# A change to a kernel

A Trainium2 kernel in raw Bass. Each change is traced through the code before it is run; then its result is given, and at the end why.

## The inputs

From the reference program:

~~~python
D_MODEL = 1024
BATCH = 1
SEQ = 256
DEPTH = 2
GRID_W = 64
NA_HEADS = 8
NA_HEAD_DIM = 64
NA_WIDTH = NA_HEADS * NA_HEAD_DIM
NA_ROWS = 8
NA_COLS = 16
Q_BLOCK_COLS = 16
KEY_BAND_COLS = Q_BLOCK_COLS + NA_COLS
N_COL_BLOCKS = GRID_W // Q_BLOCK_COLS
F_GROUPS = 4
F_GROUP_DIM = 128
F_WIDTH = F_GROUPS * F_GROUP_DIM
IN_COLS = 3 * NA_WIDTH + F_WIDTH + 2 * D_MODEL
D_FF = 2816
RMS_EPS = 1e-6
D_MIX = D_MODEL
N_MIXERS = 4
D_GROUP = D_MIX // N_MIXERS
MLA_HEADS = 4
MLA_Q_RANK = D_MODEL // 4
MLA_KV_RANK = D_MODEL // 8
MLA_NOPE = 64
MLA_ROPE = 32
MLA_V = D_GROUP // MLA_HEADS
ROPE_THETA = 10000.0
CONV_WIDTH = 3
CONV_CH = D_GROUP
POOL_WINDOWS = (2, 4, 8, 16)
POOL_GROUPS = len(POOL_WINDOWS)
POOL_CH = D_GROUP // POOL_GROUPS
SWA_HEADS = 4
SWA_KV_HEADS = 2
SWA_HEAD_DIM = D_GROUP // SWA_HEADS
SWA_WINDOW = 128
BLOCK = 128
D_FF_2 = -(-8 * D_MODEL // (3 * 256)) * 256
D_IN = sum(IN_SPLITS)
_drawn_inputs = setup_inputs
def setup_inputs(seed=0):
    out = dict(first_inputs(seed))
    for name, value in second_inputs(seed + 1).items():
        if name != "x":
            out[name + "_2"] = value
    return out
def setup_inputs(seed=0):
    import zlib
    import numpy as np
    out = dict(_drawn_inputs(seed))
    spreads = {}
    factors = {}
    for name, (base, spread) in spreads.items():
        noise = np.random.default_rng([zlib.crc32(name.encode()), seed]).standard_normal(out[name].shape)
        drawn = base * np.exp(spread * noise) if base else spread * noise
        out[name] = __import__('jax').numpy.asarray(drawn.astype(out[name].dtype))
    for name, factor in factors.items():
        out[name] = (out[name] * factor).astype(out[name].dtype)
    return out
~~~

## The kernel

This version passes the check below. Parts that the changes do not touch are left out, as marked.

~~~python
from contextlib import ExitStack
import numpy as np
import concourse.bass as bass
from concourse import mybir
F32 = mybir.dt.float32
F32R = mybir.dt.float32r
ACT = mybir.ActivationFunctionType
ALU = mybir.AluOpType
AX = mybir.AxisListType
P = 128
D = 1024
T = 256
TT = T // P
# ... lines 14 to 23 left out
GRID_W, NA_H, NA_D, NA_COLS = 64, 8, 64, 16
GRID_H = T // GRID_W
RPB_R, RPB_C = 15, 31
NA_SCALE = NA_D ** -0.5
# ... lines 28 to 31 left out
MLA_H, NOPE, ROPE, MLA_V = 4, 64, 32, 64
# ... lines 33 to 37 left out
PC = 64
# ... lines 39 to 60 left out
        at = CA_DFT_T + odd * T
# ... lines 62 to 70 left out
def second_constants():
# ... lines 72 to 88 left out
    for g, w in enumerate(WINDOWS):
        band = ((s <= t) & (s > t - w)) / np.minimum(t + 1, w) - (s == t)
        at = CB_POOL + g * 3 * P
# ... lines 92 to 94 left out
    for n, m in enumerate([t == s + 2, t == s + 1, t == s, t + P == s + 2, t + P == s + 1]):
        out[:, CB_CONV + n * P:CB_CONV + (n + 1) * P] = m
    return out
class Signals:
    def __init__(self, sem):
# ... lines 100 to 106 left out
        self.gate_bias_landed = sem("gate_bias_landed")
        self.small_landed = sem("small_landed")
        self.ident_zero = sem("ident_zero")
        self.ident_ready = sem("ident_ready")
        self.half_ready = sem("half_ready")
        self.bias_masked = sem("bias_masked")
        self.w_hi_ready = sem("w_hi_ready")
        self.w_lo_ready = sem("w_lo_ready")
        self.unit_done = sem("unit_done")
        self.x_written0 = sem("x_written0")
        self.x_written1 = sem("x_written1")
        self.sq_ready = sem("sq_ready")
        self.ms_ready = sem("ms_ready")
        self.rstd_ready = sem("rstd_ready")
        self.xn_ready0 = sem("xn_ready0")
        self.xn_ready1 = sem("xn_ready1")
        self.tr_done = sem("tr_done")
        self.xT_hi_ready = sem("xT_hi_ready")
        self.xT_lo_ready = sem("xT_lo_ready")
        self.ffn_t0_done = sem("ffn_t0_done")
        self.ffn_sum_done = sem("ffn_sum_done")
        self.silu_ready = sem("silu_ready")
        self.act_ready = sem("act_ready")
        self.actT_tr = sem("actT_tr")
        self.actT_hi = sem("actT_hi")
        self.actT_lo = sem("actT_lo")
        self.mixa_t0_done = sem("mixa_t0_done")
        self.qk_sb = sem("qk_sb")
        self.qkT_tr = sem("qkT_tr")
        self.qkT_sb = sem("qkT_sb")
        self.v_sb = sem("v_sb")
# ... lines 138 to 143 stand in the diff
        self.na_exp = sem("na_exp")
        self.naPT_done = sem("naPT_done")
        self.naPT_sb = sem("naPT_sb")
        self.na_o_done = sem("na_o_done")
        self.na_rinv = sem("na_rinv")
        self.na_o_sb = sem("na_o_sb")
        self.oT_tr = sem("oT_tr")
        self.oT_hi = sem("oT_hi")
        self.oT_lo = sem("oT_lo")
        self.uf_diff = sem("uf_diff")
        self.uf_sum = sem("uf_sum")
        self.dft1_done = sem("dft1_done")
        self.dft1_sb = sem("dft1_sb")
        self.dft2_done = sem("dft2_done")
        self.fT_hi = sem("fT_hi")
        self.fT_lo = sem("fT_lo")
        self.mix_f_ready = sem("mix_f_ready")
        self.mix_na_ready = sem("mix_na_ready")
        self.mixb_t0_done = sem("mixb_t0_done")
        self.c_sb = sem("c_sb")
        self.c_sq = sem("c_sq")
        self.c_ms = sem("c_ms")
        self.c_rstd = sem("c_rstd")
        self.cn_ready = sem("cn_ready")
        self.cT_tr = sem("cT_tr")
        self.cT_hi = sem("cT_hi")
        self.cT_lo = sem("cT_lo")
        self.sw_sb = sem("sw_sb")
        self.swqT_tr = sem("swqT_tr")
        self.swqT_sb = sem("swqT_sb")
        self.swkT_tr = sem("swkT_tr")
# ... lines 175 to 220 left out
def build(nc, a, out):
    with ExitStack() as ctx:
# ... lines 223 to 233 left out
        x = sb("x", [P, TT, D])
        xn = sb("xn", [P, TT, D])
        xTh = sb("xTh", [P, KC, T], F32R)
        xTl = sb("xTl", [P, KC, T], F32R)
        bTh = sb("bTh", [P, 8, T], F32R)
        bTl = sb("bTl", [P, 8, T], F32R)
        gain_a = sb("gain_a", [P, D])
        gain_m = sb("gain_m", [P, D])
        gain_f = sb("gain_f", [P, D])
        ident = sb("ident", [P, P])
        neghalf = sb("neghalf", [P, 8])
        eps = sb("eps", [P, 8])
        warm = sb("warm", [P, 1])
        ss = sb("ss", [P, TT])
        ms = sb("ms", [P, TT])
        rstd = sb("rstd", [P, TT])
        consts_a = sb("consts_a", [P, CA_COLS])
        shared = sb("shared", [P, TT * NA_H * T])
        bias = shared[:, :].rearrange("p (t h k) -> p t h k", t=TT, h=NA_H)
        consts_b = shared
        work = sb("work", [P, 13 * 1024])
        def area(at, *shape):
            n = int(np.prod(shape))
            v = work[:, at:at + n]
            if len(shape) == 2:
                v = v.rearrange("p (a b) -> p a b", a=shape[0])
            if len(shape) == 3:
                v = v.rearrange("p (a b c) -> p a b c", a=shape[0], b=shape[1])
            return v
        sg, act = area(12288, TT, FB), area(12800, TT, FB)
        squared = area(12288, D)
        gate = area(0, TT, 2 * D)
# ... lines 266 to 272 stand in the diff
        oTh, oTl, fTh, fTl = bTh[:, 0:4, :], bTl[:, 0:4, :], bTh[:, 4:8, :], bTl[:, 4:8, :]
        na_neg = sb("na_neg", [P, 8, 2])
        na_sum = sb("na_sum", [P, TT, NA_H])
        na_inv = sb("na_inv", [P, TT, NA_H])
        y = xn
        conv_pool_in, sw_nat = area(0, TT, BANK), area(1024, TT, BANK)
        c_nat = area(2048, TT, C_COLS)
        z = area(2048, TT, GD)
        small = area(2880, QR + KVR + CONV_W * GD + GD + SW_H)
        kvg_at, convw_at = QR, QR + KVR
        pscale_at = convw_at + CONV_W * GD
        sink_at = pscale_at + GD
        mqT, mkT = area(4352, MLA_H, T), area(5376, MLA_H, T)
        sqT = area(6400, SW_H, T)
        mP, mPT, sP, sPT = (area(7424 + i * BANK, BANK) for i in range(4))
        skT = area(9472, SW_KV, T)
        mq, mk = area(9984, TT, MLA_H * MLA_D), area(10752, TT, MLA_H * MLA_D)
        zw = area(9984, TT, CONV_W, GD)
        mv = area(11520, TT, MLA_H * MLA_V)
        ropeA, ropeB = area(12032, TT, MLA_H, ROPE), area(12288, TT, MLA_H, ROPE)
        group_squared = area(12032, 2, GD)
        krA, krB = area(12544, TT, ROPE), area(12608, TT, ROPE)
        out_gate = area(12672, TT, GD)
        cTh, cTl = bTh[:, 0:3, :], bTl[:, 0:3, :]
        plTh, plTl = bTh[:, 4:8, :], bTl[:, 4:8, :]
        c_ss, c_m, c_r = sb("c_ss", [P, TT, 2]), sb("c_m", [P, TT, 2]), sb("c_r", [P, TT, 2])
        m_neg, m_sum, m_inv = sb("m_neg", [P, 3, 4]), sb("m_sum", [P, TT, 4]), sb("m_inv", [P, TT, 4])
        s_max, s_neg, s_arg, s_snk = (sb(n, [P, 3, 4]) for n in ("s_max", "s_neg", "s_arg", "s_snk"))
        s_sum, s_den, s_inv = (sb(n, [P, TT, 4]) for n in ("s_sum", "s_den", "s_inv"))
        g_ss, g_m, g_r = (sb(n, [P, 2, TT * 2]) for n in ("g_ss", "g_m", "g_r"))
        pg = [[psum(f"pg{i}{t}") for t in range(TT)] for i in range(2)]
        acc = [psum(f"acc{i}") for i in range(4)]
# ... lines 305 to 311 left out
        def tok(t):
            return slice(t * P, (t + 1) * P)
# ... lines 314 to 330 left out
        def _(sp):
            def dram(t, offset, *dims):
                return bass.AP(tensor=a[t].tensor, offset=offset, ap=[list(d) for d in dims])
            def load(slot, rnd, pieces):
                sp.wait_ge(s.w_lo_ready, unit(slot, rnd) + 1)
                assert len(pieces) == 2
                for dst, src in pieces:
                    sp.dma_start(dst, src).then_inc(raw_landed[slot], 16)
            def rows(name, offset, pitch, slot, at, k, n):
                dst = raw[:, slot, at:at + k * n].rearrange("p (k n) -> p k n", k=k)
                return dst, dram(name, offset, (pitch, P), (pitch * P, k), (1, n))
            def broadcast(dst, name, offset, n, sem):
                sp.dma_start(dst, dram(name, offset, (0, P), (1, n))).then_inc(sem, 16)
            def block_units(name, l, pitch, width, col, n, first, rnd):
                for half in range(2):
                    i = first + half
                    at = l * (D * pitch) + half * (4 * P * pitch) + col
                    load(i % SLOTS, rnd + i // SLOTS,
                         [rows(name, at + 2 * u * P * pitch, pitch, i % SLOTS, 2 * u * n, 2, n) for u in range(2)])
            def ffn(w_in, w_out, l, rnd, breaks=((0, None),)):
                def gate_up(slots, rnds, j):
                    for half in range(2):
                        at = l * (D * 2 * F) + half * (4 * P * 2 * F) + j * FB
                        dst = raw[:, slots[half], :].rearrange("p (k n) -> p k n", k=4)
                        load(slots[half], rnds[half],
                             [(dst[:, :, u * FB:(u + 1) * FB], dram(w_in, at + u * F, (2 * F, P), (2 * F * P, 4), (1, FB)))
                              for u in range(2)])
                def down(slot, r, j):
                    at = l * (F * D) + j * (FB * D)
                    load(slot, r, [rows(w_out, at + k * P * D, D, slot, k * D, 1, D) for k in range(2)])
# ... lines 361 to 368 left out
            with sp.Fori(0, DEPTH) as l:
# ... lines 370 to 380 left out
                def attention_bias():
                    sp.wait_ge(s.rpb_spread, LOADED * NA_DR)
                    for t in range(TT):
                        for r in range(2):
# ... lines 385 to 388 left out
                            sp.dma_start(bias[GRID_W * r:GRID_W * (r + 1), t, :, :], src).then_inc(s.bias_landed, 16)
                ffn("ffn1_w_in", "ffn1_w_out", l, r1, ((0, gain), (2, gains), (4, gate_biases), (6, attention_bias)))
                rm, _, _ = mixa_stage(l)
                for b, col in enumerate((0, 512, 1024, 1536, 2048, 2560, 3072, 3584)):
                    block_units("mix_w_in", l, A_IN, 0, col, BANK, 2 * b, rm)
                for i, name in ((16, "f_w_out"), (17, "f_w_out"), (18, "na_w_out"), (19, "na_w_out")):
                    n = i % 2
                    load(i % SLOTS, rm + i // SLOTS,
                         [rows(name, l * (BANK * D) + 2 * u * P * D + n * BANK, D, i % SLOTS, 2 * u * BANK, 2, BANK)
# ... lines 398 to 404 left out
            with sp.Fori(0, DEPTH) as l:
# ... lines 406 to 417 left out
                load(4 % SLOTS, rm + 1, [rows("w_uq_2", l * (QR * nq) + k * P * nq, nq, 1, k * nq, 1, nq) for k in range(2)])
                load(5 % SLOTS, rm + 1, [rows("w_ukv_2", l * (KVR * BANK) + u * 256, BANK, 2, u * 256, 1, 256) for u in range(2)])
# ... lines 420 to 426 left out
                for i in range(4):
                    slot, at = (11 + i) % SLOTS, (2 * l + 1 - i // 2) * (4 * P * D) + (i % 2) * BANK
                    load(slot, rm + (11 + i) // SLOTS,
                         [rows("w_o_2", at + 2 * u * P * D, D, slot, 2 * u * BANK, 2, BANK) for u in range(2)])
# ... lines 431 to 435 left out
            for slot in range(2):
                sp.wait_ge(s.w_lo_ready, unit(slot, last_round) + 4)
                sp.sem_inc(raw_landed[slot], 32)
            for t in range(TT):
                sp.wait_ge(s.final_done, t + 1)
                sp.dma_start(out[0, tok(t), :], xn[:, t, :]).then_inc(s.out_stored, 16)
            sp.wait_ge(s.out_stored, 16 * TT)
        @block.gpsimd
        def _(pool):
            pool.memset(ident[:, :], 0.0).then_inc(s.ident_zero, 1)
            pool.memset(eps[:, :], EPS)
            pool.memset(neghalf[:, :], -0.5).then_inc(s.half_ready, 1)
            pool.wait_ge(s.ident_zero, 1)
            pool.affine_select(out=ident[:, :], in_=ident[:, :], compare_op=ALU.not_equal, fill=1.0, base=0,
                               pattern=[[-1, P]], channel_multiplier=1).then_inc(s.ident_ready, 1)
            pool.wait_ge(s.half_ready, 1)
            def rsqrt(mean, sums, result, n, ready, ms_sem, out_sem, count):
                pool.wait_ge(ready, count)
                pool.tensor_tensor(sums, mean, eps[:, 0:n], ALU.add).then_inc(ms_sem, 1)
                pool.wait_ge(ms_sem, count)
                pool.tensor_tensor(result, sums, neghalf[:, 0:n], ALU.pow).then_inc(out_sem, 1)
            def norm(n):
                for t in range(TT):
                    rsqrt(ss[:, t:t + 1], ms[:, t:t + 1], rstd[:, t:t + 1], 1, s.sq_ready, s.ms_ready, s.rstd_ready,
                          2 * n + t + 1)
            def spread_table():
                with nc.allow_non_contiguous_dma(reason="rows of 64 keys"):
                    for dr in range(NA_DR):
                        src = bass.AP(tensor=a["na_rpb"].tensor, offset=(dr + 8 - GRID_H) * RPB_C + RPB_C // 2,
                                      ap=[[RPB_R * RPB_C, DEPTH * NA_H], [-1, GRID_W], [1, GRID_W]])
                        pool.dma_start(spread[:, :, dr * GRID_W:(dr + 1) * GRID_W].rearrange("q h k -> h q k"), src)\
                            .then_inc(s.rpb_spread, LOADED)
            pool.wait_ge(raw_landed[1], 2 * LOADED)
            spread_table()
            with pool.Fori(0, DEPTH) as l:
                norm(3 * l)
                pool.wait_ge(s.bias_landed, 64 * l + 64)
                pool.wait_ge(s.consts_a_landed, 16 * l + 16)
                for t in range(TT):
# ... lines 475 to 480 stand in the diff
                pool.tensor_tensor(uf_parts[0], uf[:, 0, :], uf[:, 1, :], ALU.add).then_inc(s.uf_sum, 1)
                norm(3 * l + 2)
            norm(6)
            with pool.Fori(0, DEPTH) as l:
                norm(7 + 2 * l)
                for t in range(TT):
                    rsqrt(c_ss[:, t, :], c_m[:, t, :], c_r[:, t, :], 2, s.c_sq, s.c_ms, s.c_rstd, 2 * l + t + 1)
                pool.wait_ge(s.consts_b_landed, 16)
                for t in range(TT):
                    kr = c_nat[:, t, QR + KVR:C_COLS]
                    h = ROPE // 2
                    pool.tensor_tensor(krA[:, t, :], kr, rope_table(t, 0), ALU.mult)
                    pool.tensor_tensor(krB[:, t, 0:h], kr[:, h:], rope_table(t, 1)[:, 0:h], ALU.mult)
                    pool.tensor_tensor(krB[:, t, h:], kr[:, 0:h], rope_table(t, 1)[:, h:], ALU.mult).then_inc(s.krot_a, 1)
                    pool.wait_ge(s.krot_a, 2 * l + t + 1)
                    dst = mk[:, t, :].rearrange("p (h c) -> p h c", h=MLA_H)[:, :, NOPE:]
                    pool.tensor_tensor(dst, krA[:, t, :].unsqueeze(1).to_broadcast([P, MLA_H, ROPE]),
                                       krB[:, t, :].unsqueeze(1).to_broadcast([P, MLA_H, ROPE]), ALU.add).then_inc(s.krot_ready, 1)
                pool.wait_ge(s.small_landed, 80 * l + 80)
                for t in range(TT):
                    pool.wait_ge(s.z_ready, 2 * l + t + 1)
                    taps = small[:, convw_at:convw_at + CONV_W * GD].rearrange("p (i c) -> p i c", i=CONV_W)
                    pool.tensor_tensor(zw[:, t, :, :], z[:, t, :].unsqueeze(1).to_broadcast([P, CONV_W, GD]), taps,
                                       ALU.mult).then_inc(s.zw_ready, 1)
                    pool.wait_ge(s.gsq_ready, 8 * l + 4 * t + 4)
                    pool.tensor_tensor(g_m[:, t, :], g_ss[:, t, :], eps[:, 0:4], ALU.add).then_inc(s.gms_ready, 1)
                    pool.wait_ge(s.gms_ready, 2 * l + t + 1)
                    pool.tensor_tensor(g_r[:, t, :], g_m[:, t, :], neghalf[:, 0:4], ALU.pow).then_inc(s.grstd_ready, 1)
                norm(7 + 2 * l + 1)
            norm(11)
        @block.scalar
        def _(act_e):
# ... lines 513 to 525 left out
            def transposed_hi(t, o):
                for b in range(2):
                    act_e.wait_ge(s.tr_done, 4 * o + 2 * t + b + 1)
                    act_e.activation(xTh[:, 4 * b:4 * b + 4, tok(t)], pg[b][t][:, :].rearrange("p (c n) -> p c n", c=4),
# ... lines 530 to 563 left out
            def copy(dst, src, sem, scale=1.0):
                act_e.activation(dst, src, ACT.Copy, scale=scale).then_inc(sem, 1)
            def mixer_a(l):
# ... lines 567 to 569 left out
                    for i in units:
                        refill(i % SLOTS, rnd + i // SLOTS)
                def block_done(b, t):
                    if t == 0:
                        act_e.wait_ge(s.mixa_t0_done, 14 * l + b + 1)
                    else:
                        act_e.wait_ge(s.unit_done, unit(0, rnd) + 2 * b + 1 + 4)
                for b, (dst, sem) in enumerate(((q_nat, s.qk_sb), (k_nat, s.qk_sb), (v_nat, s.v_sb))):
                    for t in range(TT):
                        block_done(b, t)
                        copy(dst[:, t, :], pg[b % 2][t][:, :], sem, rstd[:, t:t + 1])
                        if t == 0:
                            refills(2 * b + 3)
                        elif b < 2:
                            refills(2 * b + 4)
                def probs_T(i):
                    act_e.wait_ge(s.naPT_done, 8 * l + i + 1)
                    copy(probsT[:, i % 2, :], acc[2][:, :], s.naPT_sb)
                def sigmoid(g, t):
                    act_e.wait_ge(s.gate_added, 8 * l + 2 * g + t + 1)
                    part = gate[:, t, g * BANK:(g + 1) * BANK]
                    act_e.activation(part, part, ACT.Sigmoid).then_inc(s.gate_sig, 1)
                for i in range(10):
                    if i < 9:
                        refills(i + 8)
                    if i < 2:
                        block_done(3, i)
                        copy(uf[:, i, :], pg[1][i][:, :], s.uf_sb, rstd[:, i:i + 1])
                    if 1 <= i <= 8:
                        probs_T(i - 1)
                    if i < 8:
# ... lines 601 to 607 stand in the diff
                        last.then_inc(s.na_exp, 1)
                    if i >= 2:
                        g = (i - 2) // 2
                        if i % 2 == 0:
                            act_e.wait_ge(s.dft1_done, 4 * l + g + 1)
                            copy(dft.rearrange("p (c i odd) -> p odd c i", c=2, odd=2),
                                 acc[1][:, :].rearrange("p (odd c i) -> p odd c i", c=2, odd=2), s.dft1_sb)
                        else:
                            act_e.wait_ge(s.dft2_done, 4 * l + g + 1)
                            copy(fTh[:, g, :], acc[1][:, 0:T], s.fT_hi)
                    if i == 8:
                        for g in range(3):
                            for t in range(TT):
                                sigmoid(g, t)
                for t in range(TT):
                    sigmoid(3, t)
                refills(17, 18, 19)
                for t in range(TT):
                    act_e.wait_ge(s.oT_tr, 2 * l + t + 1)
                    copy(oTh[:, :, tok(t)], acc[2 * t][:, :].rearrange("p (c n) -> p c n", c=4), s.oT_hi)
                refills(20, 21)
                transposed_hi(0, o + 1)
                transposed_hi(1, o + 1)
                refills(22, 23, 24)
            def mixer_b(l):
                rnd, r, o = mixb_stage(l)
                begin(rnd, r, o)
                def refills(*units):
                    for i in units:
                        refill(i % SLOTS, rnd + i // SLOTS)
                def done(b, i, t):
# ... lines 639 to 642 left out
                for t in range(TT):
# ... lines 644 to 646 left out
                    act_e.activation(xn[:, t, 0:QR], c_nat[:, t, 0:QR], ACT.Square, scale=QR ** -0.5, accum_out=c_ss[:, t, 0:1])
                    act_e.activation(xn[:, t, QR:QR + KVR], c_nat[:, t, QR:QR + KVR], ACT.Square, scale=KVR ** -0.5,
# ... lines 649 to 654 left out
                for t in range(TT):
                    act_e.wait_ge(s.cT_tr, 2 * l + t + 1)
                    copy(cTh[:, :, tok(t)], acc[t][:, 0:3 * P].rearrange("p (c n) -> p c n", c=3), s.cT_hi)
# ... lines 658 to 665 left out
                for t in range(TT):
                    act_e.wait_ge(s.swqT_tr, 2 * l + t + 1)
                    copy(sqT[0:SW_D, :, tok(t)], acc[2 + t][0:SW_D, :].rearrange("p (h n) -> p h n", h=SW_H), s.swqT_sb)
# ... lines 669 to 673 left out
                def sw_exp(i):
                    n, keys, h0, t = units_b[i]
                    act_e.wait_ge(s.sw_sinkarg, 3 * l + i + 1)
                    for e in range(n):
                        part = sP[:, e * keys:(e + 1) * keys]
                        last = act_e.activation(part, part, ACT.Exp, bias=s_neg[:, i, e:e + 1],
                                                accum_out=s_sum[:, t, h0 + e:h0 + e + 1])
                    last.then_inc(s.sw_exp, 1)
                    act_e.activation(s_snk[:, i, 0:n], s_arg[:, i, 0:n], ACT.Exp).then_inc(s.sw_sinkexp, 1)
                def mla_exp(i):
                    n, keys, h0, t = units_b[i]
                    act_e.wait_ge(s.mla_negmax, 3 * l + i + 1)
                    for e in range(n):
                        part = mP[:, e * keys:(e + 1) * keys]
                        last = act_e.activation(part, part, ACT.Exp, bias=m_neg[:, i, e:e + 1],
                                                accum_out=m_sum[:, t, h0 + e:h0 + e + 1])
                    last.then_inc(s.mla_exp, 1)
# ... lines 691 to 707 left out
                def pair_hi(k, t):
                    half = 1 - k
                    act_e.wait_ge(s.tr_done, 4 * (o + 1) + 2 * k + t + 1)
                    act_e.activation(xTh[:, 4 * half:4 * half + 4, tok(t)], pair_bank(k, t)[:, :].rearrange("p (c n) -> p c n", c=4),
                                     ACT.Copy).then_inc(s.xT_hi_ready, 1)
                in_copy(0)
                for t in range(TT):
                    act_e.wait_ge(s.mlaT_tr, 4 * l + 3 + t)
                    copy(mkT[0:MLA_D, :, tok(t)], pg[1][t][0:MLA_D, :].rearrange("p (h n) -> p h n", h=MLA_H), s.mlaT_k_sb)
# ... lines 717 to 728 left out
                for b in range(2):
                    last = act_e.activation(plTh[0:PC, 2 * b:2 * b + 2, :], pg[0][b][0:PC, :].rearrange("p (g n) -> p g n", g=2), ACT.Copy)
                last.then_inc(s.pooled_hi, 1)
# ... lines 732 to 757 left out
            with act_e.Fori(0, DEPTH) as l:
                for m, (rnd, f, n, o) in enumerate(ffn_stages_a(l)):
# ... lines 760 to 771 left out
        def _(v):
# ... lines 773 to 775 left out
            def operand(n, t, gain, landed, count, half=None):
                v.wait_ge(landed, count)
                for b in range(2) if half is None else (half,):
                    part = slice(b * BANK, (b + 1) * BANK)
                    v.wait_ge(x_written[t], LOADED + 2 * n - (half == 0))
                    v.tensor_tensor(xn[:, t, part], x[:, t, part], gain[:, part], ALU.mult).then_inc(xn_ready[t], 1)
            def transposed_lo(t, o, halves=(0, 1)):
                for b in halves:
                    v.wait_ge(s.xT_hi_ready, 4 * o + 2 * t + b + 1)
                    part = slice(4 * b, 4 * b + 4)
                    v.tensor_tensor(xTl[:, part, tok(t)], pg[b][t][:, :].rearrange("p (c n) -> p c n", c=4),
                                    f32(xTh[:, part, tok(t)]), ALU.subtract).then_inc(s.xT_lo_ready, 1)
# ... lines 788 to 801 left out
            def ffn(rnd, f, n, o, factor, gain=None, next_gain=None):
# ... lines 803 to 810 left out
                def product_lo(j, par):
                    v.wait_ge(s.actT_hi, STEPS * f + j + 1)
                    part = slice(2 * par, 2 * par + 2)
# ... lines 814 to 827 left out
                        v.wait_ge(s.unit_done, unit(2, rnd + STEPS - 1) + 4)
                    else:
                        v.wait_ge(s.ffn_sum_done, 3 * f + 2 * t + n2 + 1)
                    residual(t, n2, acc[2 * t + n2], factor)
                if not next_gain:
                    for t in range(TT):
                        for n2 in range(2):
                            add(t, n2)
                    return
                for n2 in range(2):
                    add(0, n2)
                    operand(n + 1, 0, *next_gain, half=n2)
                add(1, 0)
                operand(n + 1, 1, *next_gain, half=0)
                transposed_lo(0, o + 1, halves=(0,))
                refill(1, rnd + STEPS)
                transposed_lo(0, o + 1, halves=(1,))
                add(1, 1)
                operand(n + 1, 1, *next_gain, half=1)
            def mixer_a(l, next_gain):
                rnd, r, o = mixa_stage(l)
                begin(rnd, r, o, None)
                def refills(*units):
                    for i in units:
                        refill(i % SLOTS, rnd + i // SLOTS)
                def done(b, i, t):
                    if t == 0:
                        v.wait_ge(s.mixa_t0_done, 14 * l + b + 1)
                    else:
                        v.wait_ge(s.unit_done, unit(0, rnd) + i + 4)
                refills(3, 4, 5, 6)
# ... lines 859 to 867 stand in the diff
                def add_gate_bias(g, t):
                    done(4 + g, 2 * (4 + g) + 1, t)
                    part = gate[:, t, g * BANK:(g + 1) * BANK]
# ... lines 871 to 880 stand in the diff
                def normalise(t):
                    v.wait_ge(s.na_exp, 8 * l + 4 * t + 4)
                    v.reciprocal(na_inv[:, t, :], na_sum[:, t, :]).then_inc(s.na_rinv, 1)
                    v.wait_ge(s.na_rinv, 2 * l + t + 1)
                    v.wait_ge(s.na_o_done, 8 * l + 4 * t + 4)
                    v.tensor_tensor(o_nat[:, t, :].rearrange("p (h c) -> p h c", h=NA_H),
                                    acc[3][:, :].rearrange("p (h c) -> p h c", h=NA_H),
                                    na_inv[:, t, :].unsqueeze(2).to_broadcast([P, NA_H, NA_D]), ALU.mult).then_inc(s.na_o_sb, 1)
                for i in range(10):
                    if i == 6:
                        normalise(0)
                    if i < 9:
                        refills(i + 8)
                    if i >= 2:
                        add_gate_bias((i - 2) // 2, i % 2)
                    if i < 8:
                        softmax_max(i)
                    if i >= 2 and i % 2 == 1:
                        g = (i - 2) // 2
                        v.wait_ge(s.fT_hi, 4 * l + g + 1)
                        v.tensor_tensor(fTl[:, g, :], acc[1][:, 0:T], f32(fTh[:, g, :]), ALU.subtract).then_inc(s.fT_lo, 1)
                def mixed(n, t, g):
                    return gate[:, t, g * D + n * BANK:g * D + (n + 1) * BANK]
                def from_fourier(n, t):
                    done(8 + n, 16 + n, t)
                    v.wait_ge(s.gate_sig, 8 * l + 8)
                    v.tensor_tensor(xn[:, t, n * BANK:(n + 1) * BANK], pg[n][t][:, :], mixed(n, t, 1), ALU.mult)\
                        .then_inc(s.mix_f_ready, 1)
                def from_attention(n, t):
                    done(10 + n, 18 + n, t)
                    part = mixed(n, t, 0)
# ... lines 912 to 914 left out
                    full = xn[:, t, n * BANK:(n + 1) * BANK]
# ... lines 916 to 921 left out
                for t in range(TT):
                    v.wait_ge(s.oT_hi, 2 * l + t + 1)
                    v.tensor_tensor(oTl[:, :, tok(t)], acc[2 * t][:, :].rearrange("p (c n) -> p c n", c=4),
                                    f32(oTh[:, :, tok(t)]), ALU.subtract).then_inc(s.oT_lo, 1)
# ... lines 926 to 953 left out
            def mixer_b(l, next_gain):
# ... lines 955 to 967 left out
                for t in range(TT):
                    v.wait_ge(s.c_rstd, 2 * l + t + 1)
                    for i, (c0, c1) in enumerate(((0, QR), (QR, QR + KVR))):
                        last = v.scalar_tensor_tensor(c_nat[:, t, c0:c1], c_nat[:, t, c0:c1], c_r[:, t, i:i + 1], small[:, c0:c1],
                                                      ALU.mult, ALU.mult)
                    last.then_inc(s.cn_ready, 1)
                refills(4)
                for t in range(TT):
                    v.wait_ge(s.cT_hi, 2 * l + t + 1)
                    v.tensor_tensor(cTl[:, :, tok(t)], acc[t][:, 0:3 * P].rearrange("p (c n) -> p c n", c=3),
                                    f32(cTh[:, :, tok(t)]), ALU.subtract).then_inc(s.cT_lo, 1)
                refills(5, 6, 7)
                for t in range(TT):
# ... lines 981 to 983 left out
                    dst = mq[:, t, :].rearrange("p (h c) -> p h c", h=MLA_H)
                    cos = rope_table(t, 0).unsqueeze(1).to_broadcast([P, MLA_H, ROPE])
                    sin = rope_table(t, 1).unsqueeze(1)
                    v.tensor_copy(dst[:, :, 0:NOPE], q4[:, :, 0:NOPE])
# ... lines 988 to 992 left out
                    v.tensor_tensor(dst[:, :, NOPE:], ropeA[:, t, :, :], ropeB[:, t, :, :], ALU.add).then_inc(s.q_sb, 1)
# ... lines 994 to 1006 left out
                def mla_max(i):
# ... lines 1008 to 1010 left out
                    p3 = mP.rearrange("p (e k) -> p e k", e=n)
                    v.scalar_tensor_tensor(p3, acc[0][:, :].rearrange("p (e k) -> p e k", e=n), MLA_D ** -0.5,
                                           mask.unsqueeze(1).to_broadcast([P, n, keys]), ALU.mult, ALU.add).then_inc(s.mla_biased, 1)
                    v.wait_ge(s.mla_biased, 3 * l + i + 1)
                    v.tensor_reduce(m_neg[:, i, 0:n], p3, AX.X, ALU.max, negate=True).then_inc(s.mla_negmax, 1)
                def sw_out(t):
                    for i in ((0,), (1, 2))[t]:
                        n, keys, h0, _ = units_b[i]
                        v.wait_ge(s.sw_sinkexp, 3 * l + i + 1)
                        last = v.tensor_tensor(s_den[:, t, h0:h0 + n], s_sum[:, t, h0:h0 + n], s_snk[:, i, 0:n], ALU.add)
                    last.then_inc(s.sw_den, 1)
# ... lines 1022 to 1041 left out
                def scale_pair(k, t):
                    v.wait_ge(s.grstd_ready, 2 * l + k + 1)
                    for i, g in enumerate(pairs_b[k]):
                        c = slice(g * GD, (g + 1) * GD)
                        last = v.scalar_tensor_tensor(xn[:, t, c], y[:, t, c], g_r[:, k, 2 * t + i:2 * t + i + 1], gain_m[:, c],
                                                      ALU.mult, ALU.mult)
                    last.then_inc(xn_ready[t], 1)
                def pair_lo(k, t):
                    half = 1 - k
                    part = slice(4 * half, 4 * half + 4)
                    v.wait_ge(s.xT_hi_ready, 4 * (o + 1) + 2 * k + t + 1)
                    v.tensor_tensor(xTl[:, part, tok(t)], pair_bank(k, t)[:, :].rearrange("p (c n) -> p c n", c=4),
                                    f32(xTh[:, part, tok(t)]), ALU.subtract).then_inc(s.xT_lo_ready, 1)
                sw_max(0)
                for t, bank in ((0, 0), (1, 2)):
                    v.wait_ge(s.mlaT_tr, 4 * l + t + 1)
                    v.tensor_copy(mqT[0:MLA_D, :, tok(t)], acc[bank][0:MLA_D, :].rearrange("p (h n) -> p h n", h=MLA_H)).then_inc(s.mlaT_q_sb, 1)
# ... lines 1059 to 1067 left out
                for b in range(2):
                    part = slice(2 * b, 2 * b + 2)
                    last = v.tensor_tensor(plTl[0:PC, part, :], pg[0][b][0:PC, :].rearrange("p (g n) -> p g n", g=2),
                                           f32(plTh[0:PC, part, :]), ALU.subtract)
                last.then_inc(s.pooled_lo, 1)
# ... lines 1073 to 1107 left out
            def final(n, count, dst, sems, step):
                v.wait_ge(s.gain_m_landed, count)
                for t in range(TT):
                    v.wait_ge(s.rstd_ready, 2 * n + t + 1)
                    v.scalar_tensor_tensor(dst[:, t, :], x[:, t, :], rstd[:, t:t + 1], gain_m[:, :], ALU.mult, ALU.mult)\
                        .then_inc(sems[t], step)
            v.sem_inc(s.w_lo_ready, SLOTS)
            for t in range(TT):
                v.sem_inc(xn_ready[t], 1)
# ... lines 1117 to 1126 left out
            final(11, 16 * (2 * DEPTH + 2), xn, (s.final_done, s.final_done), 1)
        @block.tensor
        def _(pe):
            def product(dst, pairs, first=True, last=True):
                for i, (xh, xl, wh, wl) in enumerate(pairs):
                    pe.matmul(dst, xh, wh, start=first and i == 0, stop=False)
                    pe.matmul(dst, xh, wl, start=False, stop=False)
                    mm = pe.matmul(dst, xl, wh, start=False, stop=last and i == len(pairs) - 1)
# ... lines 1135 to 1137 left out
            def transposes(t, b, o):
                pe.wait_ge(xn_ready[t], 2 * o + b + 2)
                for c in range(4):
                    at = (4 * b + c) * P
                    tr = pe.transpose(pg[b][t][:, c * P:(c + 1) * P], xn[:, t, at:at + P], ident[:, :])
                tr.then_inc(s.tr_done, 1)
# ... lines 1144 to 1147 left out
            def half_block(t, half, slot, rnd, n, bank, amid=None, first=0):
                if t == 0:
                    split_ready(slot, rnd)
                for k0 in range(0, 4, 2):
                    if k0 and amid:
                        amid()
                    pairs = [(xTh[:, 4 * half + k, tok(t)], xTl[:, 4 * half + k, tok(t)], *weights(slot, k * n, n)) for k in (k0, k0 + 1)]
                    mm = product(bank[:, 0:n], pairs, first=half == first and k0 == 0, last=half != first and k0 == 2)
# ... lines 1156 to 1178 left out
            def ffn(rnd, f, n, o, alone):
# ... lines 1180 to 1188 left out
                def added(t, par, slot, n2, k, first, last):
                    return product(acc[2 * t + n2][:, :], [(bTh[:, 2 * par + k, tok(t)], bTl[:, 2 * par + k, tok(t)],
                                                            *weights(slot, k * D + n2 * BANK, BANK))], first=first, last=last)
# ... lines 1192 to 1208 left out
                            if t == 0 or n2 == 0:
                                mm.then_inc(s.ffn_sum_done, 1)
                            if t == 1:
                                if n2 == 1:
                                    mm.then_inc(s.unit_done, 1)
                                if not alone[1]:
                                    transposes(0, n2, o + 1)
                def step(j, par, amid=None, first=False):
                    full_block((2, 0), (rnd + j, rnd + j + 1), BANK, pg[1 - par], s.ffn_t0_done, amid=amid)
                    down(j, par, 1, rnd + j + 1, first)
                step(0, 0, {(0, 1): lambda: turn(0, 0)}, first=True)
                with pe.Fori(0, (STEPS - 3) // 2) as jj:
                    step(2 * jj + 1, 1)
                    step(2 * jj + 2, 0)
                step(STEPS - 2, 1)
                last_down(2, rnd + STEPS - 1)
            def mixer_a(l):
                rnd, r, o = mixa_stage(l)
                def slots(i):
                    return ((i % SLOTS, (i + 1) % SLOTS), (rnd + i // SLOTS, rnd + (i + 1) // SLOTS))
                def in_block(b, before=None):
                    full_block(*slots(2 * b), BANK, pg[b % 2], s.mixa_t0_done, before)
                first_block(*slots(0), BANK, pg[0], s.mixa_t0_done, o)
                in_block(1)
                def heads_T(src, n):
                    for t in range(TT):
                        pe.wait_ge(s.qk_sb, 4 * l + 2 * n + t + 1)
                        for c in range(4):
                            tr = pe.transpose(acc[2 * n + t][:, c * P:(c + 1) * P], src[:, t, c * P:(c + 1) * P], ident[:, :])
                        tr.then_inc(s.qkT_tr, 1)
                heads_T(q_nat, 0)
# ... lines 1240 to 1254 stand in the diff
                        for kt in range(TT):
                            at = e * T + kt * P
                            tr = pe.transpose(acc[2][:, at:at + P], probs[:, i % 2, at:at + P], ident[:, :])
                    tr.then_inc(s.naPT_done, 1)
                def attend(i):
                    t, hp = i // 4, i % 4
                    pe.wait_ge(s.naPT_sb, 8 * l + i + 1)
# ... lines 1262 to 1268 stand in the diff
                                           v_nat[:, kt, h * NA_D:(h + 1) * NA_D], start=kt == 0, stop=kt == 1)
                    mm.then_inc(s.na_o_done, 1)
                def dft_positions(g):
                    if g == 0:
                        pe.wait_ge(s.uf_sum, l + 1)
                        pe.wait_ge(s.consts_a_landed, 16 * l + 16)
                    else:
                        pe.wait_ge(s.fT_lo, 4 * l + g)
                    for odd in range(2):
                        at = CA_DFT_T + odd * T
                        mm = pe.matmul(acc[1][:, odd * T:(odd + 1) * T], uf_parts[odd][:, g * FC:(g + 1) * FC], consts_a[:, at:at + T],
                                       start=True, stop=True)
                    mm.then_inc(s.dft1_done, 1)
                def dft_channels(g):
                    pe.wait_ge(s.dft1_sb, 4 * l + g + 1)
                    for n in range(2):
                        mm = pe.matmul(acc[1][:, 0:T], consts_a[:, CA_DFT_C + n * FC:CA_DFT_C + (n + 1) * FC],
                                       dft[:, n * T:(n + 1) * T], start=n == 0, stop=n == 1)
                    mm.then_inc(s.dft2_done, 1)
                for i in range(10):
                    b, t = 3 + i // 2, i % 2
                    sl, rn = slots(2 * b)
                    if b >= 6 and t == 0:
                        pe.wait_ge(s.gate_added, 8 * l + 2 * (b - 5))
                    if b == 4 and t == 0:
                        pe.wait_ge(s.v_sb, 2 * l + 2)
                    if b == 5 and t == 0:
                        pe.wait_ge(s.uf_sb, 2 * l + 2)
                    for half in range(2):
                        mm = half_block(t, half, sl[half], rn[half], BANK, pg[b % 2][t])
                        if t == 1:
# ... lines 1300 to 1310 left out
                def out_projection(i, idx, src_h, src_l, banks, between=None):
                    split_ready(i % SLOTS, rnd + i // SLOTS)
                    for t in range(TT):
                        if t == 1 and between:
                            between()
                        mm = product(banks[t][:, :], [(src_h[:, k, tok(t)], src_l[:, k, tok(t)], *weights(i % SLOTS, k * BANK, BANK))
# ... lines 1317 to 1336 left out
            def mixer_b(l):
# ... lines 1338 to 1352 left out
                for t in range(TT):
                    mm = product(acc[t][:, 0:nq], [(cTh[:, k, tok(t)], cTl[:, k, tok(t)], *weights(1, k * nq, nq)) for k in range(2)])
                    mm.then_inc(s.mixb_t0_done if t == 0 else s.unit_done, 1)
                split_ready(2, rnd + 1)
                for t in range(TT):
                    mm = product(acc[2 + t][:, :], [(cTh[:, 2, tok(t)], cTl[:, 2, tok(t)], *weights(2, 0, BANK))])
# ... lines 1359 to 1372 left out
                def sw_scores(i):
# ... lines 1374 to 1380 left out
                    for e in range(n):
                        mm = pe.matmul(acc[1][:, e * keys:(e + 1) * keys], sqT[0:SW_D, h0 + e, tok(t)],
                                       skT[0:SW_D, (h0 + e) // 2, 0:keys], start=True, stop=True)
                    mm.then_inc(s.sw_scores, 1)
                def mla_scores(i):
# ... lines 1386 to 1391 left out
                    for e in range(n):
                        mm = pe.matmul(acc[0][:, e * keys:(e + 1) * keys], mqT[0:MLA_D, h0 + e, tok(t)],
# ... lines 1394 to 1442 left out
                def conv():
# ... lines 1444 to 1447 left out
                    for t in range(TT):
# ... lines 1449 to 1451 left out
                        for n, (m, taps) in enumerate(terms):
                            mm = pe.matmul(pg[1][1][:, t * GD:(t + 1) * GD], m, taps, start=n == 0, stop=n == len(terms) - 1)
                    mm.then_inc(s.conv_done, 1)
                def pooled():
                    pe.wait_ge(s.in_sb, 2 * l + 2)
                    for g in range(4):
                        dst = pg[0][g // 2][0:PC, (g % 2) * T:(g % 2 + 1) * T]
                        band = consts_b[:, CB_POOL + g * 3 * P:CB_POOL + (g + 1) * 3 * P]
                        chans = slice(GD + g * PC, GD + (g + 1) * PC)
                        pe.matmul(dst, conv_pool_in[:, 0, chans], band[:, 0:T], start=True, stop=False)
                        mm = pe.matmul(dst[:, P:T], conv_pool_in[:, 1, chans], band[:, T:], start=False, stop=True)
                    mm.then_inc(s.pooled_done, 1)
                def pool_mix():
                    pe.wait_ge(s.pooled_lo, l + 1)
                    split_ready(2, rnd + 2)
                    for t in range(TT):
                        for g in range(4):
                            mm = product(pg[0][0][:, t * GD + g * PC:t * GD + (g + 1) * PC],
                                         [(plTh[0:PC, g, tok(t)], plTl[0:PC, g, tok(t)],
                                           whi[0:PC, 2, g * PC:(g + 1) * PC], wlo[0:PC, 2, g * PC:(g + 1) * PC])])
                    mm.then_inc(s.unit_done, 1)
                def pair_T(k, t):
# ... lines 1474 to 1480 left out
                    for c in range(4):
                        at = (4 * half + c) * P
                        tr = pe.transpose(pair_bank(k, t)[:, c * P:(c + 1) * P], xn[:, t, at:at + P], ident[:, :])
                    tr.then_inc(s.tr_done, 1)
# ... lines 1485 to 1543 left out
            pe.sem_inc(s.unit_done, SLOTS)
# ... lines 1545 to 1568 left out
~~~

## The check

Each version is built for the chip and then run in the instruction-level simulator with its race detector on. The run must end, and the outputs must be finite and agree with the reference within bounds. A version can fail by a data race, a semaphore race, a deadlock, NaN or inf, wrong values, a read of memory that it has not written, or a refusal by the build. The simulator fills memory that was never written with NaN and refuses most reads of bytes that still belong to an earlier tile. The race detector takes semaphore waits and drains, with what follows from them, as order. Queue order serves between TensorE's matmuls and transposes, except in the row-tile case below; on another engine it does not order a compute instruction's write after an earlier compute instruction's read, whatever the distance. It also counts as data races, when nothing orders them, two engines on one PSUM bank and 32-partition quadrant, reads included; two matmuls from different row tiles of one tiling mode into one bank and quadrant; and two Pool instructions in which different Q7 cores both read or both write the same 16 partitions, the cores being counted from each operand's start partition. A wait on an engine's compute instruction covers its earlier compute instructions. Most reads of SBUF or PSUM bytes last written under another tensor's name are refused, padding included.

## Change 1, to the kernel above

~~~diff
--- before.py
+++ after.py
@@ -138,6 +138,8 @@
         self.uf_sb = sem("uf_sb")
         self.gate_added = sem("gate_added")
         self.gate_sig = sem("gate_sig")
+        self.kd_free = sem("kd_free")
+        self.kd_zeroed = sem("kd_zeroed")
         self.na_scores = sem("na_scores")
         self.na_biased = sem("na_biased")
         self.na_negmax = sem("na_negmax")
@@ -266,7 +268,8 @@
         q_nat, k_nat = area(4096, TT, BANK), area(5120, TT, BANK)
         o_nat = q_nat
         v_nat, uf = area(6144, TT, BANK), area(7168, TT, BANK)
-        qT, kT = area(8192, 4, T), area(9216, 4, T)
+        qT = area(8192, 4, T)
+        kD = xn[:, :, :].rearrange("p t d -> p (t d)").rearrange("p (c e k) -> p c e k", c=4, e=2)
         probs, probsT = area(10240, 2, BANK), area(11264, 2, BANK)
         dft = area(12288, BANK)
         uf_parts = uf[:, 0, :], area(12800, BANK)
@@ -475,6 +478,9 @@
                     for h in range(NA_H):
                         pool.tensor_tensor(bias[:, t, h, :], bias[:, t, h, :], consts_a[:, CA_MASK:], ALU.add).then_inc(s.bias_masked, 1)
                 norm(3 * l + 1)
+                pool.wait_ge(s.tr_done, 4 * (4 * l + 1) + 4)
+                pool.sem_inc(s.kd_free, 1)
+                pool.memset(xn[:, :, :], 0.0).then_inc(s.kd_zeroed, 1)
                 pool.wait_ge(s.uf_sb, 2 * l + 2)
                 pool.tensor_tensor(uf_parts[1], uf[:, 0, :], uf[:, 1, :], ALU.subtract).then_inc(s.uf_diff, 1)
                 pool.wait_ge(s.uf_diff, l + 1)
@@ -601,7 +607,7 @@
                         act_e.wait_ge(s.na_negmax, 8 * l + i + 1)
                         t, hp = i // 4, i % 4
                         for e in range(2):
-                            h = 4 * (hp // 2) + hp % 2 + 2 * e
+                            h = 2 * hp + e
                             part = probs[:, i % 2, e * T:(e + 1) * T]
                             last = act_e.activation(part, part, ACT.Exp, bias=na_neg[:, i, e:e + 1],
                                                     accum_out=na_sum[:, t, h:h + 1])
@@ -859,9 +865,15 @@
                 def heads_T(n, dst, t, bank):
                     v.wait_ge(s.qkT_tr, 4 * l + n + 1)
                     v.tensor_copy(dst[:, :, tok(t)], bank[:, :].rearrange("p (c n) -> p c n", c=4)).then_inc(s.qkT_sb, 1)
-                for n, dst in enumerate((qT, kT)):
-                    for t in range(TT):
-                        heads_T(2 * n + t, dst, t, acc[2 * n + t])
+                for t in range(TT):
+                    heads_T(t, qT, t, acc[t])
+                v.wait_ge(s.kd_zeroed, l + 1)
+                for t in range(TT):
+                    v.wait_ge(s.qkT_tr, 4 * l + 2 + t + 1)
+                    for e in range(2):
+                        rows = slice(NA_D * e, NA_D * (e + 1))
+                        last = v.tensor_copy(kD[rows, :, e, tok(t)], acc[2 + t][rows, :].rearrange("p (c n) -> p c n", c=4))
+                    last.then_inc(s.qkT_sb, 1)
                 refills(7)
                 v.wait_ge(s.bias_masked, TT * NA_H * (l + 1))
                 v.wait_ge(s.gate_bias_landed, 32 * l + 32)
@@ -871,10 +883,9 @@
                     v.scalar_tensor_tensor(part, pg[g % 2][t][:, :], rstd[:, t:t + 1], part, ALU.mult, ALU.add).then_inc(s.gate_added, 1)
                 def softmax_max(i):
                     t, hp = i // 4, i % 4
-                    h = 4 * (hp // 2) + hp % 2
                     v.wait_ge(s.na_scores, 8 * l + i + 1)
                     p3 = probs[:, i % 2, :].rearrange("p (e k) -> p e k", e=2)
-                    v.scalar_tensor_tensor(p3, acc[0][:, :].rearrange("p (e k) -> p e k", e=2), NA_SCALE, bias[:, t, h:h + 3:2, :],
+                    v.scalar_tensor_tensor(p3, acc[0][:, :].rearrange("p (e k) -> p e k", e=2), NA_SCALE, bias[:, t, 2 * hp:2 * hp + 2, :],
                                            ALU.mult, ALU.add).then_inc(s.na_biased, 1)
                     v.wait_ge(s.na_biased, 8 * l + i + 1)
                     v.tensor_reduce(na_neg[:, i, :], p3, AX.X, ALU.max, negate=True).then_inc(s.na_negmax, 1)
@@ -1240,15 +1251,11 @@
                 in_block(2, {(1, 1): lambda: heads_T(k_nat, 1)})
                 def scores(i):
                     t, hp = i // 4, i % 4
-                    rows = slice(64 * (hp % 2), 64 * (hp % 2) + 64)
                     if i >= 1:
                         pe.wait_ge(s.na_biased, 8 * l + i)
                     else:
                         pe.wait_ge(s.qkT_sb, 4 * l + 4)
-                    for e in range(2):
-                        c = 2 * (hp // 2) + e
-                        mm = pe.matmul(acc[0][:, e * T:(e + 1) * T], qT[rows, c, tok(t)], kT[rows, c, :], start=True, stop=True)
-                    mm.then_inc(s.na_scores, 1)
+                    pe.matmul(acc[0][:, :], qT[:, hp, tok(t)], kD[:, hp, :, :], start=True, stop=True).then_inc(s.na_scores, 1)
                 def probs_T(i):
                     pe.wait_ge(s.na_exp, 8 * l + i + 1)
                     for e in range(2):
@@ -1262,7 +1269,7 @@
                     if i == 4:
                         pe.wait_ge(s.na_o_sb, 2 * l + 1)
                     for e in range(2):
-                        h = 4 * (hp // 2) + hp % 2 + 2 * e
+                        h = 2 * hp + e
                         for kt in range(TT):
                             at = e * T + kt * P
                             mm = pe.matmul(acc[3][:, h * NA_D:(h + 1) * NA_D], probsT[:, i % 2, at:at + P],
~~~

### Trace

1. The hunks, in order.
 - Signals: new semaphores `kd_free` and `kd_zeroed`.
 - Buffers: `kT` (work 9216..10239) goes. `kD` becomes a view of `xn`, [128, 4, 2, 256]. `qT` stays at 8192.
 - Pool: after `norm(3 * l + 1)`, a wait on `tr_done`, an increment of `kd_free`, and a memset of all of `xn`, incrementing `kd_zeroed`.
 - ACT exp: head index becomes `2 * hp + e`, as the column of `na_sum`.
 - DVE: q copies are unchanged in form. K copies become two half-partition copies per t from `acc[2 + t]` into `kD`, with one `qkT_sb` per t.
 - DVE `softmax_max`: the bias slice becomes `2 * hp:2 * hp + 2`.
 - PE `scores`: one 128-row matmul into all of `acc[0]` replaces two 64-row ones.
 - PE `attend`: head index becomes `2 * hp + e`.

2. Shape of `kD`. `xn` is [128, 2, 1024], flattened to 2048 = 4·2·256, so k = 256. Address of (c, e, k) is 512c + 256e + k. The destination `kD[rows, :, e, tok(t)]` is [64, 4, 128]. The source `acc[2 + t][rows, :]` seen as (c n) is [64, 4, 128]. They match. For e=1 both start at partition 64, a 32-aligned start, and the 64 partitions fit. It is a single-source copy, so there is no pair of SBUF inputs in different quadrants.

3. What lies in each row. PE transposes `src[:, t, c*128:(c+1)*128]` to columns c of the bank. Partition r of chunk c is therefore channel 128c + r: head 2c in rows 0..63 and head 2c+1 in rows 64..127. `kD[:, c, 0, :]` gets head 2c in the lower rows, and `kD[:, c, 1, :]` gets head 2c+1 in the upper rows. The other rows stay at the memset's 0.

4. Scores. `pe.matmul(acc[0][:, :], qT[:, hp, tok(t)], kD[:, hp, :, :], ...)` contracts 128 rows. In columns e·256+k the rows of the other head meet zeros, so the result is q·k of head 2hp+e. For i=0: t=0, hp=0, heads 0 and 1. For i=5: t=1, hp=1, heads 2 and 3. For i=7: heads 6 and 7. Could zero times something give NaN? `qT` is written over all 128 partitions by the q copies, and its values are finite. No.

5. Legality of that matmul. Stationary is 128 columns and moving is 2·256 = 512 elements, which the Trainium skill ("TensorE: Matmul & The Clock Gate") gives as the maximum for all dtypes. Output is 512 fp32, one 2 KiB bank. Both operands are F32, as before. The output is written as [128, 512] and the moving operand as [128, 2, 256]. The element counts and order agree, and the moving part is contiguous. The Trainium skill does not say that the dimension split must match, so this leaves a small doubt about the builder only.

6. Head order elsewhere. Bias slice for i=5 is heads 2:4 in order e. Exp writes `na_sum[:, 1, 2]` and `[:, 1, 3]`. `attend` multiplies probsT part e by `v_nat` head 2hp+e into `acc[3]` columns h·64. All three agree with step 4, and over hp=0..3 every h from 0 to 7 appears once. `normalise(t)` waits for `na_exp` and `na_o_done` at 8l+4t+4, after all four pairs, so the order within them does not matter.

7. Accumulation in `acc[3]`: each head runs kt=0 with start and kt=1 with stop back to back. A later head's start clears bits but not data, and earlier heads are complete. This closes.

8. Is `xn` still needed when Pool clears it? Its readers before are the mixer-input transposes. `transposes` waits `xn_ready[t]` at 2·o+b+2 and increments `tr_done` per (t, b), four per stage. Consumers wait `4 * o + 2 * t + b + 1`, whose last value is 4o+4. Pool waits 4·(4l+1)+4: 8 at l=0 and 24 at l=1. The stage function is left out. The printed calls give ffn1, the mixer input o, the mixed output o+1 and ffn2, four stages per layer, so the mixer input is 4l+1. The value matches.

9. Could Pool's clear race with DVE's operand writes to `xn`? Each of those writes is waited for by PE through `xn_ready` before its transpose, and Pool waits for the last transpose. Ordered. After the K copies of step 10, the next writer in `mixer_a` is `from_fourier`, long after. The projection banks `pg` are separate memory, and the product reads `xTh`/`xTl`, not `xn`.

10. Memset against K copies: `pool.memset(xn[:, :, :], 0.0).then_inc(s.kd_zeroed, 1)` against `v.wait_ge(s.kd_zeroed, l + 1)`. One increment per layer gives 1 then 2. Closed, including the write-after-write.

11. K copies against PE: each t increments `qkT_sb` on the e=1 copy, and a wait on it covers the e=0 one. The count per layer is 2 (q) + 2 (k) = 4, and `scores(0)` waits 4l+4. The K copies wait `qkT_tr` at 4l+3 and 4l+4, the same values as the old n=2,3 calls.

12. PSUM banks: DVE reads `acc[2]` after its transpose group. PE may then write `acc[3]`, another bank. `acc[0]` is first rewritten after 4l+4, and for i≥1 after `na_biased` 8l+i, so DVE's read has finished. The 64-row tiles at different rows in one bank vanish here, which removes a hazard instead of adding one.

13. Write of `xn` after PE's last read of `kD`: `softmax_max(7)` waits `na_scores` 8l+8 on DVE, ahead of `from_fourier`'s `v.tensor_tensor(xn[...])`. Ordered by a semaphore. Layer 1's memset follows further PE transposes that come after the scores.

14. Can it deadlock? Pool's memset needs the mixer transposes, whose own wait is for DVE operands. It precedes Pool's `uf_sb` wait, and ACT's q/k copies need `rstd`, which Pool produces before the new wait. DVE, blocked on `kd_zeroed`, has already issued `refills(3, 4, 5, 6)`; PE's transposes lie in its first block, before those units. No cycle.

15. `kd_free` has no waiter: one plain Pool increment per layer, no race and no hang. The Pool memset starts at partition 0, so each core writes its own 16 partitions and no cross-core overlap arises. GpSimd touches SBUF only.

16. Name of the bytes: `kD` is `xn` itself, so reads stay under the writer's name. No printed line still uses `kT`. The work area shrinks in use and no space is added.

17. Weighing. No fault was found. The riskiest new access is Pool's clear of the whole `xn`, closed by `pool.wait_ge(s.tr_done, 4 * (4 * l + 1) + 4)`. Its value rests on stage numbering inferred from printed calls. The other residual is the unequal dimension split of the matmul operands. The forecast is that the version passes.

Verdict before the run: it passes the check (chance of passing: 86 in 100).

### Result

The version passed the check. It also gave the right result on a Trainium2 chip.

## Why change 1 passed

A near version failed with a data race:

~~~text
RaceCondition: Serialization hazard (Pool instruction with Q7 core 4 writing SBUF partitions 64-79 then Pool instruction with Q7 core 0 writing SBUF partitions 64-79): the earlier instruction is Pool instruction #41 and engine Pool is only synchronized with Pool instructions through #40 when the current instruction issues; two Q7 cores both reading, or both writing, the same 16 SBUF partitions at the same time can corrupt data and hang the Pool engine (seen on trn2 hardware). Make the Pool engine wait for the earlier instruction's completion before it issues the current one.
Earlier instruction:
[cut]
~~~

From that version to this one:

~~~diff
--- before.py
+++ after.py
@@ -481,6 +481,5 @@
                 pool.wait_ge(s.tr_done, 4 * (4 * l + 1) + 4)
                 pool.sem_inc(s.kd_free, 1)
-                pool.memset(kD[0:NA_D, :, 1, :], 0.0)
-                pool.memset(kD[NA_D:, :, 0, :], 0.0).then_inc(s.kd_zeroed, 1)
+                pool.memset(xn[:, :, :], 0.0).then_inc(s.kd_zeroed, 1)
                 pool.wait_ge(s.uf_sb, 2 * l + 2)
                 pool.tensor_tensor(uf_parts[1], uf[:, 0, :], uf[:, 1, :], ALU.subtract).then_inc(s.uf_diff, 1)
@@ -869,4 +868,5 @@
                 for t in range(TT):
                     heads_T(t, qT, t, acc[t])
+                v.wait_ge(s.kd_zeroed, l + 1)
                 for t in range(TT):
                     v.wait_ge(s.qkT_tr, 4 * l + 2 + t + 1)
@@ -1256,5 +1256,4 @@
                     else:
                         pe.wait_ge(s.qkT_sb, 4 * l + 4)
-                        pe.wait_ge(s.kd_zeroed, l + 1)
                     pe.matmul(acc[0][:, :], qT[:, hp, tok(t)], kD[:, hp, :, :], start=True, stop=True).then_inc(s.na_scores, 1)
                 def probs_T(i):
~~~

The easiest place to break was Pool's zero fill of `kD`. The settled rule is that a Pool instruction's Q7 cores are counted from the operand's start partition, and the check refuses two unordered Pool instructions in which different cores write the same 16 partitions.

The near version used `pool.memset(kD[NA_D:, :, 0, :], 0.0)`, which starts at partition 64, so core 0 writes 64-79. Its partner `kD[0:NA_D, :, 1, :]` spans 64 partitions from 0 and so uses cores 0 to 3 only. The message names core 4 on 64-79, which needs an instruction starting at 0 and reaching past partition 64. That is likely the last `pow` of `norm(3 * l + 1)`. Pool waits `ms_sem` for the add before it, but waits for no completion of the `pow`, which fits "only synchronized with Pool instructions through #40". The `tr_done` wait covers PE's transposes and not that `pow`.

`pool.memset(xn[:, :, :], 0.0)` starts at 0 over 128 partitions, so core 4 keeps 64-79 in both instructions. It also zeroes the bytes that DVE fills with K. `v.wait_ge(s.kd_zeroed, l + 1)` orders the copies after it, and the wait on `qkT_sb` at 4l+4 carries that order to PE.

The trace in hindsight. Step 15 decided it: the memset starts at partition 0. Steps 8 and 10 closed other risks of the fill.

Step 12 is false where it says the change "removes a hazard". The old pair of matmuls for one i shared the same `rows`, and successive i were ordered by `pe.wait_ge(s.na_biased, 8 * l + i)`.

Step 14's "PE's transposes lie in its first block" is false for t=0: the ffn's last step issues `transposes(0, n2, o + 1)` under `if not alone[1]`, and DVE's `transposed_lo(0, o + 1, ...)` in `ffn` expects them there. The absence of a cycle stands.

Step 8's stage number rested on a left-out function. The pass supports it, and settles step 5's doubt about [128, 512] against [128, 2, 256].

To carry over. When a Pool fill covers only upper partitions, count its Q7 cores from its own start partition and compare them with every earlier Pool instruction that no wait or drain covers. When the fill is widened to start at 0, check that writers of the newly covered bytes wait for it.
